# A change to a kernel

A Trainium2 kernel in Tile. Each change is traced through the code before it is run; then its result is given, and at the end why.

## The inputs

From the reference program:

~~~python
D_MODEL = 1024
BATCH = 1
SEQ = 512
DEPTH = 2
ATTN_HEADS_PER_GROUP = 8
ATTN_HEAD_DIM = 128
ATTN_WINDOWS = (128, 512, 2048)
ATTN_DILATIONS = (1, 4, 16)
N_ATTN_GROUPS = 3
ATTN_BLOCK = 128
ROPE_THETA = 500000.0
ROPE_DIM = ATTN_HEAD_DIM // 4
ATTN_QKV_WIDTH = N_ATTN_GROUPS * 3 * ATTN_HEADS_PER_GROUP * ATTN_HEAD_DIM
ATTN_OUT_WIDTH = ATTN_HEADS_PER_GROUP * ATTN_HEAD_DIM
SSM_EXPAND = 2
SSM_D_INNER = SSM_EXPAND * D_MODEL
SSM_HEAD_DIM = 64
SSM_HEADS = SSM_D_INNER // SSM_HEAD_DIM
SSM_STATE = 128
SSM_GROUPS = 8
SSM_CONV = 4
SSM_CHUNK = 128
SSM_CONV_DIM = SSM_D_INNER + 2 * SSM_GROUPS * SSM_STATE
SSM_IN_WIDTH = SSM_D_INNER + SSM_CONV_DIM + SSM_HEADS
D_FF = 2816
FFN_CONV = 3
NORM_EPS = 1e-5
kernel_name = "hybrid_dilated_attn_mamba2_convffn"
_drawn_inputs = setup_inputs
def setup_inputs(seed: int = 0) -> dict:
    key = jax.random.key(seed)
    ks = jax.random.split(key, 20)
    n_attn = (DEPTH + 1) // 2
    n_ssm = DEPTH // 2
    f32 = jnp.float32
    def nrm(k, shape, scale):
        return jax.random.normal(k, shape, dtype=f32) * scale
    u = jax.random.uniform(ks[7], (n_ssm, SSM_HEADS), dtype=f32)
    dt0 = jnp.exp(u * (math.log(0.1) - math.log(0.001)) + math.log(0.001))
    dt0 = jnp.maximum(dt0, 1e-4)
    dt_bias = dt0 + jnp.log(-jnp.expm1(-dt0))
    a_log = jnp.log(jax.random.uniform(ks[8], (n_ssm, SSM_HEADS), dtype=f32, minval=1.0, maxval=16.0))
    return {
        "x": nrm(ks[0], (BATCH, SEQ, D_MODEL), 1.0),
        "mix_norm_w": 1.0 + nrm(ks[1], (DEPTH, D_MODEL), 0.02),
        "attn_w_qkv": nrm(ks[2], (n_attn, D_MODEL, ATTN_QKV_WIDTH), D_MODEL ** -0.5),
        "attn_w_o": nrm(ks[3], (n_attn, ATTN_OUT_WIDTH, D_MODEL), ATTN_OUT_WIDTH ** -0.5),
        "ssm_w_in": nrm(ks[4], (n_ssm, D_MODEL, SSM_IN_WIDTH), D_MODEL ** -0.5),
        "ssm_conv_w": nrm(ks[5], (n_ssm, SSM_CONV, SSM_CONV_DIM), SSM_CONV ** -0.5),
        "ssm_conv_b": nrm(ks[6], (n_ssm, SSM_CONV_DIM), 0.01),
        "ssm_dt_bias": dt_bias,
        "ssm_a_log": a_log,
        "ssm_d": 1.0 + nrm(ks[9], (n_ssm, SSM_HEADS), 0.1),
        "ssm_norm_w": 1.0 + nrm(ks[10], (n_ssm, SSM_D_INNER), 0.02),
        "ssm_w_out": nrm(ks[11], (n_ssm, SSM_D_INNER, D_MODEL), SSM_D_INNER ** -0.5),
        "ffn_norm_w": 1.0 + nrm(ks[12], (DEPTH, D_MODEL), 0.02),
        "ffn_w_up": nrm(ks[13], (DEPTH, D_MODEL, 2 * D_FF), D_MODEL ** -0.5),
        "ffn_conv_w": nrm(ks[14], (DEPTH, FFN_CONV, 2 * D_FF), FFN_CONV ** -0.5),
        "ffn_conv_b": nrm(ks[15], (DEPTH, 2 * D_FF), 0.01),
        "ffn_w_down": nrm(ks[16], (DEPTH, D_FF, D_MODEL), D_FF ** -0.5),
        "final_norm_w": 1.0 + nrm(ks[17], (D_MODEL,), 0.02),
    }
def setup_inputs(seed=0):
    import zlib
    import numpy as np
    out = dict(_drawn_inputs(seed))
    spreads = {}
    factors = {'ssm_conv_b': 5.482, 'ssm_norm_w': 4.131, 'ffn_conv_b': 5.106, 'final_norm_w': 2.876}
    for name, (base, spread) in spreads.items():
        noise = np.random.default_rng([zlib.crc32(name.encode()), seed]).standard_normal(out[name].shape)
        drawn = base * np.exp(spread * noise) if base else spread * noise
        out[name] = __import__('jax').numpy.asarray(drawn.astype(out[name].dtype))
    for name, factor in factors.items():
        out[name] = (out[name] * factor).astype(out[name].dtype)
    return out
~~~

## The kernel

This version passes the check below.

~~~python
import math
from contextlib import ExitStack, nullcontext
import numpy as np
import concourse.bass as bass
import concourse.tile as tile
from concourse import mybir
from concourse._compat import with_exitstack
F32 = mybir.dt.float32
F32R = mybir.dt.float32r
AF = mybir.ActivationFunctionType
ALU = mybir.AluOpType
P = 128
S = 512
D = 1024
KD = D // P
DFF = 2816
NFF = DFF // P
NH = 8
NG = 3
DIL = 4
HD = 128
ROPE = 32
THETA = 500000.0
NSH = 32
NSG = 8
NCH = S // P
EPS = 1e-5
NEG = -1e30
FF_PARTS = ((0, 8), (8, 8), (16, 6))
C_MIX = 0
C_FFN = C_MIX + 2 * KD
C_FIN = C_FFN + 2 * KD
C_GN = C_FIN + KD
C_SCW = C_GN + 16
C_SCB = C_SCW + 32 * 4
C_FCW = C_SCB + 32
C_FCB = C_FCW + 2 * 44 * 3
C_DSK = C_FCB + 2 * 44
C_DTB = C_DSK + 16
C_ALG = C_DTB + NSH
C_END = C_ALG + NSH
SWAP = [(i + 16) % 32 for i in range(32)]
@with_exitstack
def trunk(ctx: ExitStack, tc: tile.TileContext, A, out):
    nc = tc.nc
    V, SC, G, T = nc.vector, nc.scalar, nc.gpsimd, nc.tensor
    dma = nc.sync.dma_start
    cp = ctx.enter_context(tc.tile_pool(name="cp", bufs=1))
    wr = ctx.enter_context(tc.tile_pool(name="wr", bufs=4))
    wh = ctx.enter_context(tc.tile_pool(name="wh", bufs=5))
    k2 = ctx.enter_context(tc.tile_pool(name="k2", bufs=2))
    sm = ctx.enter_context(tc.tile_pool(name="sm", bufs=4))
    ps = ctx.enter_context(tc.tile_pool(name="ps", bufs=3, space=bass.MemoryType.PSUM))
    att = tc.tile_pool(name="att", bufs=2)
    s3 = att.__enter__()
    def mm_bank(name):
        return ps.tile([P, 512], F32, tag="mm", name=name, bufs=3)
    def aux_bank(name):
        return ps.tile([P, 512], F32, tag="aux", name=name, bufs=3)
    def side_bank(name):
        return ps.tile([P, 512], F32, tag="side", name=name, bufs=2)
    def t2(name, tag, bufs, pool=k2, dtype=F32):
        return pool.tile([P, 512], dtype, tag=tag, name=name, bufs=bufs)
    kept = []
    def high_low(name):
        high = t2(f"{name}h", "high", 8, dtype=F32R)
        if not kept:
            k2.tile([P, 32], F32, tag="gap3", name="gap3", bufs=1)
        kept.append(name)
        return high, t2(f"{name}l", "low", 8, dtype=F32R)
    par = cp.tile([P, C_END], F32, tag="par", name="par")
    ident = cp.tile([P, P], F32, tag="ident", name="ident")
    tri = cp.tile([P, P], F32, tag="tri", name="tri")
    ones = cp.tile([P, P], F32, tag="ones", name="ones")
    mhalf = cp.tile([P, 4], F32, tag="mhalf", name="mhalf")
    rcol = cp.tile([P, 4], F32, tag="rcol", name="rcol")
    xh = [cp.tile([P, S], F32R, tag=f"xh{k}", name=f"xh{k}") for k in range(KD)]
    cp.tile([P, 32], F32, tag="gap1", name="gap1")
    xl = [cp.tile([P, S], F32R, tag=f"xl{k}", name=f"xl{k}") for k in range(KD)]
    rbc = cp.tile([P, S], F32, tag="rbc", name="rbc")
    cp.tile([P, 8], F32, tag="gap", name="gap")
    k2.tile([P, 24], F32, tag="gap2", name="gap2", bufs=1)
    dma(par[:, :C_FFN], A["par"][:, :C_FFN])
    V.memset(ones, 1.0)
    V.memset(mhalf, -0.5)
    SC.copy(rcol, mhalf)
    def col(c):
        return par[:, c : c + 1]
    def load_unit(src, name, n=1024, pieces=1, low=V, at=0):
        raw = wr.tile([P, 1024], F32, tag="raw", name=f"raw_{name}")
        hi, lo = (wh.tile([P, 1088], F32R, tag=t, name=f"{t}_{name}")[:, at : at + 1024] for t in ("hi", "lo"))
        for i in range(pieces):
            s = slice(i * n // pieces, (i + 1) * n // pieces)
            dma(raw[:, s], src[:, s])
            if i < pieces - 1:
                V.tensor_copy(hi[:, s], raw[:, s])
            else:
                SC.copy(hi[:, s], raw[:, s])
            low.tensor_tensor(lo[:, s], raw[:, s], hi.bitcast(F32)[:, s], op=ALU.subtract)
        return hi, lo
    def in_turns(ap):
        return ap.rearrange("p (a b f) -> p b a f", b=4, f=4)
    def long_product(dst, w, x, first, last):
        T.matmul(in_turns(dst), w, in_turns(x), start=first, stop=last)
    def mm3(dst, hi, lo, at, rh, rl, first, last):
        w_h = hi[:, at * P : (at + 1) * P]
        w_l = lo[:, at * P : (at + 1) * P]
        long_product(dst, w_h, rh, first, False)
        long_product(dst, w_h, rl, False, False)
        long_product(dst, w_l, rh, False, last)
    early = {}
    def project(src, name, low=V):
        if name in early:
            return early.pop(name)
        hi, lo = load_unit(src, name, low=low)
        t = mm_bank(name)
        for k in range(KD):
            mm3(t, hi, lo, k, xh[k], xl[k], k == 0, k == KD - 1)
        return t
    def norm_and_project(ssum, srcs):
        units = [(load_unit(src, name), mm_bank(name), name) for src, name in srcs]
        def part(i, ks):
            (hi, lo), t, _ = units[i]
            for k in ks:
                mm3(t, hi, lo, k, xh[k], xl[k], k == 0, k == KD - 1)
        with tc.manual_schedule(engines={mybir.EngineType.PE}):
            part(0, range(KD - 1))
            part(1, range(KD - 1))
            part(0, [KD - 1])
            part(1, [KD - 1])
            inv_rms(ssum, D, rcol)
            part(2, range(5))
            p = along_free(rcol, "rb")
            SC.copy(rbc, p)
            part(2, range(5, KD))
        for _, t, name in units:
            early[name] = t
    def prep(k, src, c_w, ssum):
        split(k, src, c_w)
        square(k, src, ssum)
    def split(k, src, c_w):
        SC.activation(xh[k], src, AF.Copy, scale=col(c_w + k))
        V.scalar_tensor_tensor(
            xl[k], src, col(c_w + k), xh[k].bitcast(F32), op0=ALU.mult, op1=ALU.subtract
        )
    def square(k, src, ssum, add=G):
        if k == 0:
            SC.activation(ssum, src, AF.Square)
        else:
            sq = t2("sq", "sq", 2)[:, : src.shape[-1]]
            SC.activation(sq, src, AF.Square)
            add.tensor_tensor(ssum, ssum, sq, op=ALU.add)
    def inv_rms(ssum, n, r, more=None, bank=aux_bank):
        p = bank("ss")
        cn = r.shape[-1]
        parts = [ssum] if more is None else [ssum, more]
        for i, part in enumerate(parts):
            for j in range(cn):
                T.matmul(
                    p[:, j : j + 1], part[:, j * P : (j + 1) * P], ones[:, 0:1], start=i == 0 and j == 0,
                    stop=i == len(parts) - 1 and j == cn - 1, skip_group_check=True,
                )
        ms = sm.tile([P, 4], F32, tag="ms", name="ms")
        mean = V.tensor_scalar(ms[:, :cn], p[:, 0:cn], 1.0 / n, EPS, op0=ALU.mult, op1=ALU.add)
        G.tensor_tensor(r, ms[:, :cn], mhalf[:, :cn], op=ALU.pow)
        return mean
    def along_free(r, name, bank=aux_bank):
        p = bank(name)
        for j in range(r.shape[-1]):
            T.matmul(
                p[:, j * P : (j + 1) * P], r[:, j : j + 1].to_broadcast([P, P]), ident,
                start=True, stop=True,
            )
        return p
    def down(n, load, ms, operand, kn, done, width=512, depth=1, late=False):
        held = []
        def finish():
            m, p, hi, lo, at = held.pop(0)
            mm3(p, hi, lo, at + kn - 1, *operand(kn - 1), kn == 1, True)
            done(m, p)
        for m in ms:
            hi, lo, at = load(m)
            p = mm_bank(f"{n}{m}")[:, :width]
            for c in range(kn - 1):
                if late and m == 2 and c == 3:
                    finish()
                    finish()
                mm3(p, hi, lo, at + c, *operand(c), c == 0, False)
            if len(held) == depth and not (late and m == 1):
                finish()
            held.append((m, p, hi, lo, at))
        while held:
            finish()
    vt = {}
    def v_steps(g, half, pieces=1):
        state = {}
        n = f"v{g}{half}"
        def load(u):
            if u not in state:
                state[u] = load_unit(A["wv"][((g - 1) * 2 + half) * 4 + u], f"{n}{u}", pieces=pieces, at=48)
            return state[u]
        def step(u, bs=(0, 1)):
            if u == 0:
                state["p"] = [mm_bank(f"{n}{j}") for j in range(3)] + [aux_bank(f"{n}3")]
            hi, lo = load(u)
            for j in range(4):
                js = slice(j * P, (j + 1) * P)
                for b in bs:
                    k = 2 * u + b
                    cs = slice(b * 512, (b + 1) * 512)
                    p = state["p"][j]
                    long_product(p, xh[k][:, js], hi[:, cs], k == 0, False)
                    long_product(p, xl[k][:, js], hi[:, cs], False, False)
                    long_product(p, xh[k][:, js], lo[:, cs], False, k == KD - 1)
            if u == 3 and bs[-1]:
                tiles = []
                for j in range(4):
                    v = t2(f"{n}_{j}", "v", 12, s3)
                    SC.activation(v, state["p"][j], AF.Copy, scale=rcol[:, j : j + 1])
                    tiles.append(v)
                vt[g, half] = tiles
        return load, [lambda *bs, u=u: step(u, *bs) for u in range(4)]
    ssum = t2("ssum", "ssum", 2)
    xps = []
    load, first = v_steps(1, 0, 2)
    warm = side_bank("warm")
    for _ in range(11):
        T.matmul(warm[:, 0:P], ones, ones, start=True, stop=True)
    with tc.manual_schedule(engines={mybir.EngineType.SP}):
        for k in range(KD):
            xp = t2(f"xp{k}", "v", 12, s3)
            dma(xp, A["xp"][k])
            split(k, xp, C_MIX)
            xps.append(xp)
            if k % 2 == 0:
                load(k // 2)
            elif k < 7:
                first[k // 2]()
        dma(ident, A["ident"])
        dma(par[:, C_FFN:], A["par"][:, C_FFN:])
    for k, xp in enumerate(xps):
        square(k, xp, ssum, V)
    load2, second = v_steps(2, 0)
    with tc.manual_schedule(engines={mybir.EngineType.PE}):
        first[3]((0,))
        with tc.manual_schedule(engines={mybir.EngineType.DVE}):
            inv_rms(ssum, D, rcol)
            load2(0)
        first[3]((1,))
        rb = along_free(rcol, "rb")
    SC.copy(rbc, rb)
    cr = t2("cr", "cr", 1, s3)
    sr = t2("sr", "sr", 1, s3)
    dma(cr, A["ropec"])
    dma(sr[0:ROPE, :], A["ropes"])
    mask = s3.tile([P, 512], F32, tag="mask", name="mask", bufs=1)
    dma(mask, A["mask"])
    V.tensor_tensor(cr, cr, rbc, op=ALU.mult)
    V.tensor_tensor(sr[0:ROPE, :], sr[0:ROPE, :], rbc[0:ROPE, :], op=ALU.mult)
    dma(tri, A["tri"])
    for f in second:
        f()
    qk, v0 = {}, {}
    def in_blocks(ap):
        return ap.rearrange("p (n r l) -> p r n l", n=4, r=DIL)
    def by_residue(ap):
        return ap.rearrange("p (r n l) -> p r n l", n=4, r=DIL)
    def qk_step(h, g, c):
        n = f"qk{h}{g}{c}"
        p = project(A["wqk"][h * 7 + 2 * g + c], n)
        t = t2(n, "qk", 10, s3)
        at, of = (in_blocks, by_residue) if g == 0 else ((lambda ap: ap),) * 2
        V.tensor_tensor(at(t), of(p), of(cr), op=ALU.mult)
        rot = t2("rot" + n, "rot", 2, s3)
        R = slice(0, ROPE)
        V.stream_shuffle(rot[R, :], p[R, :], SWAP)
        G.tensor_tensor(rot[R, :], rot[R, :], sr[R, :], op=ALU.mult)
        G.tensor_tensor(at(t)[R], at(t)[R], of(rot)[R], op=ALU.add)
        qk[h, g, c] = t
    def v0_step(h):
        n = f"v0{h}"
        p = project(A["wqk"][h * 7 + 6], n)
        t = t2("t" + n, "vt", 1, s3)
        V.tensor_tensor(in_blocks(t), by_residue(p), by_residue(rbc), op=ALU.mult)
        pv = aux_bank("pv")
        for j in range(4):
            T.transpose(pv[:, j * P : (j + 1) * P], t[:, j * P : (j + 1) * P], ident)
        v0[h] = t2(n, "v0", 2, s3)
        SC.copy(v0[h], pv)
    def qk_steps(h):
        steps = [lambda g=g, c=c: qk_step(h, g, c) for g in range(NG) for c in range(2)]
        return steps + [lambda: v0_step(h)]
    scale = HD ** -0.5
    oh, ol = [], []
    def attend(h):
        q, kk = ([qk[h, g, c] for g in range(NG)] for c in range(2))
        half = h // 4
        es = slice(h % 4 * P, (h % 4 + 1) * P)
        prs, pts = {}, {}
        own = sm.tile([P, 3, 2, 4], F32, tag="own", name="own", bufs=2)
        oth = sm.tile([P, 2, 2, 4], F32, tag="oth", name="oth", bufs=2)
        neg = sm.tile([P, 2, 4], F32, tag="neg", name="neg", bufs=2)
        def scores(i0):
            for i in (i0, i0 + 1):
                sc = side_bank("sc")
                ii = slice(i * P, (i + 1) * P)
                k0 = P if i == 0 else 0
                T.matmul(sc[:, k0:256], q[0][:, ii], kk[0][:, i * P - P + k0 : (i + 1) * P], start=True, stop=True)
                T.matmul(sc[:, 256:384], q[1][:, ii], kk[1][:, ii], start=True, stop=True)
                T.matmul(sc[:, 384:512], q[2][:, ii], kk[2][:, ii], start=True, stop=True)
                pr = t2("pr", "pr", 7, s3)
                prs[i] = pr
                for w, cs in enumerate((slice(k0, 256), slice(256, 512))):
                    V.tensor_tensor_reduce(
                        out=pr[:, cs], in0=sc[:, cs], in1=mask[:, cs], scale=1.0, scalar=NEG * 2,
                        op0=ALU.add, op1=ALU.max, accum_out=own[:, w, 0, i : i + 1],
                    )
                V.tensor_scalar(neg[:, :, i], own[:, 0:2, 0, i], -scale, None, op0=ALU.mult)
                for w, cs in enumerate((slice(k0, 256), slice(256, 512))):
                    SC.activation(
                        pr[:, cs], pr[:, cs], AF.Exp, bias=neg[:, w, i : i + 1], scale=scale,
                        accum_out=own[:, w, 1, i : i + 1],
                    )
        def join():
            V.tensor_copy(own[:, 2], own[:, 0])
            for a in range(4):
                for b in range(4):
                    V.tensor_copy(oth[32 * b : 32 * b + 32, :, :, a], own[32 * a : 32 * a + 32, 1:3, :, b])
            w = sm.tile([P, 5, 2, 4], F32, tag="join", name="join", bufs=2)
            top, ex, f = w[:, 0], w[:, 1:3], w[:, 3]
            V.tensor_tensor(top, own[:, 0:2, 0], oth[:, :, 0], op=ALU.max)
            V.tensor_tensor(ex[:, 0], own[:, 0:2, 0], top, op=ALU.subtract)
            V.tensor_tensor(ex[:, 1], oth[:, :, 0], top, op=ALU.subtract)
            SC.activation(ex, ex, AF.Exp, scale=scale)
            V.tensor_tensor(f, own[:, 0:2, 1], ex[:, 0], op=ALU.mult)
            V.tensor_tensor(top, oth[:, :, 1], ex[:, 1], op=ALU.mult)
            V.tensor_tensor(f, f, top, op=ALU.add)
            V.reciprocal(f, f)
            V.tensor_tensor(w[:, 4], ex[:, 0], f, op=ALU.mult)
            return w[:, 4]
        def by_key(i):
            k0 = P if i == 0 else 0
            pr = prs[i]
            for w, cs in enumerate((slice(k0, 256), slice(256, 512))):
                V.tensor_scalar(pr[:, cs], pr[:, cs], share[:, w, i : i + 1], None, op0=ALU.mult)
            pp = aux_bank("pp")
            for b in range(k0 // P, 4):
                T.transpose(pp[:, b * P : (b + 1) * P], pr[:, b * P : (b + 1) * P], ident)
            pt = t2("pt", "pt", 4, s3)
            SC.copy(pt[:, k0:], pp[:, k0:])
            pts[i] = pt
        def values(i):
            ii = slice(i * P, (i + 1) * P)
            for b in range(max(i - 1, 0), i + 1):
                T.matmul(
                    po[:, ii], v0[h][:, b * P : (b + 1) * P], pts[i][:, (b - i + 1) * P : (b - i + 2) * P],
                    start=b == max(i - 1, 0), stop=b == i,
                )
            for g in (1, 2):
                T.matmul(
                    pg[:, ii], vt[g, half][i][:, es],
                    pts[i][:, (g + 1) * P : (g + 2) * P], start=g == 1, stop=g == 2,
                )
        scores(0)
        yield
        scores(2)
        yield
        share = join()
        yield
        by_key(0)
        by_key(1)
        yield
        po, pg = aux_bank(f"po{h}"), aux_bank(f"pg{h}")
        values(0)
        by_key(2)
        values(1)
        by_key(3)
        yield
        values(2)
        values(3)
        o = t2(f"o{h}", "o", 1, s3)
        SC.copy(in_blocks(o), by_residue(pg))
        V.tensor_tensor(o, o, po, op=ALU.add)
        o_h, o_l = high_low(f"o{h}")
        SC.copy(o_h, o)
        V.tensor_tensor(o_l, o, o_h.bitcast(F32), op=ALU.subtract)
        oh.append(o_h)
        ol.append(o_l)
    def weave(core, shares, fill):
        cost = [getattr(f, "products", 24) for f in fill]
        done = 0
        for i in range(len(shares)):
            next(core, None)
            while done < len(fill) and sum(cost[:done]) * sum(shares) < sum(cost) * sum(shares[: i + 1]):
                fill[done]()
                done += 1
    wo_held = {}
    def wo_first(m):
        hi, lo = load_unit(A["wo"][m], f"wo{m}")
        p = mm_bank(f"wo{m}") if m < 3 or m > 4 else (aux_bank, side_bank)[m - 3](f"wo{m}")
        for h in range(NH - 1):
            mm3(p, hi, lo, h, oh[h], ol[h], h == 0, False)
        wo_held[m] = (hi, lo, p)
    for f in qk_steps(0):
        f()
    for h in range(NH):
        if h < NH - 1:
            fill = qk_steps(h + 1)
            if h == NH - 2:
                fill.pop()
        else:
            fill = qk_steps(h)[-1:] + [lambda m=m: wo_first(m) for m in range(3)]
        core = attend(h)
        weave(core, [1] * (DIL + 1), fill if h == NH - 1 else fill[:-1])
        with tc.manual_schedule(engines={mybir.EngineType.PE}):
            next(core, None)
            if h == NH - 1:
                wo_first(3)
                wo_first(4)
        if h < NH - 1:
            fill[-1]()
        if h == 3:
            for f in v_steps(1, 1)[1] + v_steps(2, 1)[1]:
                f()
    att.__exit__(None, None, None)
    lp = ctx.enter_context(tc.tile_pool(name="lp", bufs=1, reuse_waits="tile"))
    xr = [lp.tile([P, S], F32, tag=f"xr{k}", name=f"xr{k}") for k in range(KD)]
    for k in range(KD):
        dma(xr[k], A["xt"][k])
    def natural(ap):
        return ap.rearrange("p (n l r) -> p n r l", n=4, r=DIL)
    ssum = t2("ssum1", "ssum", 2)
    for m in range(KD):
        if m not in wo_held:
            wo_first(m)
        hi, lo, p = wo_held[m]
        mm3(p, hi, lo, NH - 1, oh[-1], ol[-1], False, True)
        V.tensor_tensor(
            natural(xr[m]), natural(xr[m]), p.rearrange("p (n r l) -> p n r l", n=4, r=DIL),
            op=ALU.add
        )
        prep(m, xr[m], C_FFN, ssum)
    def conv(dst, src, c_w, c_b, taps):
        SC.activation(dst, src, AF.Identity, bias=col(c_b), scale=col(c_w + taps - 1))
        for j in range(1, taps):
            V.scalar_tensor_tensor(
                dst[:, j:], src[:, : S - j], col(c_w + taps - 1 - j), dst[:, j:],
                op0=ALU.mult, op1=ALU.add,
            )
    def ffn(layer, done):
        for part, (c0, cn) in enumerate(FF_PARTS):
            gh, gl = [], []
            for c in range(c0, c0 + cn):
                ab = []
                for gu in range(2):
                    i = 2 * c + gu
                    n = f"u{layer}_{i}"
                    p = project(A["wup"][layer * 44 + i], n)
                    us = t2("us" + n, "us", 3, lp)
                    V.tensor_tensor(us, p, rbc, op=ALU.mult)
                    a = t2("a" + n, "a", 13, lp)
                    conv(a, us, C_FCW + (layer * 44 + i) * 3, C_FCB + layer * 44 + i, 3)
                    ab.append(a)
                SC.activation(ab[0], ab[0], AF.Silu)
                by = V if layer == 1 and c == NFF - 1 else G
                by.tensor_tensor(ab[1], ab[0], ab[1], op=ALU.mult)
                g_h, g_l = high_low(f"g{c}")
                SC.copy(g_h, ab[1])
                by.tensor_tensor(g_l, ab[1], g_h.bitcast(F32), op=ALU.subtract)
                gh.append(g_h)
                gl.append(g_l)
            n = cn * P
            def load(m):
                i = (layer * len(FF_PARTS) + part) * KD + m
                return (*load_unit(A["wdn"][i][:, :n], f"wd{i}", n), 0)
            def add(m, p):
                V.tensor_tensor(xr[m], xr[m], p, op=ALU.add)
                if part == len(FF_PARTS) - 1:
                    done(m)
            if layer == 1 and part == len(FF_PARTS) - 1:
                finish(load, lambda c: (gh[c], gl[c]), cn)
                return
            with tc.manual_schedule(engines={mybir.EngineType.PE}):
                down(f"wd{layer}{part}", load, range(KD), lambda c: (gh[c], gl[c]), cn, add, late=True)
    def up_first(layer):
        return [(A["wup"][layer * 44 + i], f"u{layer}_{i}") for i in range(3)]
    norm_and_project(ssum, up_first(0))
    ssum_a = t2("ssum2", "ssum", 2)
    ffn(0, lambda m: prep(m, xr[m], C_MIX + KD, ssum_a))
    norm_and_project(ssum_a, [(A["wdt"], "wdt"), (A["win"][0], "xs00"), (A["win"][2], "b0")])
    def b3(ap, n):
        return ap.unsqueeze(3).to_broadcast([ap.shape[0], ap.shape[1], ap.shape[2], n])
    c3 = lambda ap: ap.rearrange("p (c h) -> p c h", c=NCH)
    def cst(name):
        return lp.tile([P, P], F32, tag=name, name=name)
    dtt, adt, acs, dec, cdec = (cst(n) for n in ("dtt", "adt", "acs", "dec", "cdec"))
    rows = tc.dram_tile([NSH, S], F32, name="rows")
    dt3, dec3, cd3 = c3(dtt), c3(dec), c3(cdec)
    def decay_rates():
        p = project(A["wdt"], "wdt")
        draw = t2("draw", "us", 3, lp)
        V.tensor_tensor(draw[0:NSH, :], p[0:NSH, :], rbc[0:NSH, :], op=ALU.mult)
        pd = aux_bank("pd")
        for j in range(NCH):
            T.transpose(pd[:, j * NSH : (j + 1) * NSH], draw[0:NSH, j * P : (j + 1) * P], ident[0:NSH, 0:NSH])
        yield
        w = [t2("dtw", "tmp", 2, lp) for _ in range(2)]
        z, e, s1, sq1 = (w[0][:, i * P : (i + 1) * P] for i in range(4))
        po1, alg = (w[1][:, i * P : (i + 1) * P] for i in range(2))
        V.tensor_tensor(
            c3(z), c3(pd[:, 0:P]), par[:, C_DTB : C_DTB + NSH].unsqueeze(1).to_broadcast([P, NCH, NSH]),
            op=ALU.add,
        )
        V.scalar_tensor_tensor(e, z, -1.0, z, op0=ALU.mult, op1=ALU.max)
        SC.activation(e, e, AF.Exp, scale=-1.0)
        V.tensor_scalar(s1, e, 2.0, None, op0=ALU.add)
        V.reciprocal(s1, s1)
        V.tensor_tensor(s1, s1, e, op=ALU.mult)
        V.tensor_tensor(sq1, s1, s1, op=ALU.mult)
        V.tensor_scalar(po1, sq1, 1.0 / 17, None, op0=ALU.mult)
        for i in range(7, 0, -1):
            V.scalar_tensor_tensor(po1, po1, 1.0 / (2 * i + 1), sq1, op0=ALU.add, op1=ALU.mult)
        V.scalar_tensor_tensor(po1, po1, 1.0, s1, op0=ALU.add, op1=ALU.mult)
        V.tensor_scalar(z, z, 0.0, None, op0=ALU.max)
        V.scalar_tensor_tensor(dtt, po1, 2.0, z, op0=ALU.mult, op1=ALU.add)
        SC.activation(alg[:, 0:NSH], par[:, C_ALG : C_ALG + NSH], AF.Exp)
        V.scalar_tensor_tensor(
            c3(adt), c3(dtt), -1.0, alg[:, 0:NSH].unsqueeze(1).to_broadcast([P, NCH, NSH]),
            op0=ALU.mult, op1=ALU.mult,
        )
        yield
        pa = aux_bank("pa")
        T.matmul(pa[:, 0:P], tri, adt, start=True, stop=True)
        T.matmul(pa[:, P : 2 * P], ones, adt, start=True, stop=True)
        V.tensor_copy(acs, pa[:, 0:P])
        V.tensor_tensor(dec, pa[:, P : 2 * P], acs, op=ALU.subtract)
        SC.activation(dec, dec, AF.Exp)
        SC.activation(cdec, pa[:, P : 2 * P], AF.Exp)
        pr_ = aux_bank("prow")
        for c in range(NCH):
            T.matmul(pr_[0:NSH, c * P : (c + 1) * P], adt[:, c * NSH : (c + 1) * NSH], tri, start=True, stop=True)
        ar = t2("ar", "us", 3, lp)
        V.tensor_copy(ar[0:NSH, :], pr_[0:NSH, :])
        dma(rows, ar[0:NSH, :])
    latest = {}
    def queued(name):
        return tc.issue_after(latest.pop(name).ins) if name in latest else nullcontext()
    def ssm_tile(i, c_conv, name):
        p = project(A["win"][i], name, V if c_conv is not None else G)
        us = t2("us" + name, *(("a", 13) if c_conv is None else ("us", 3)), lp)
        with queued("mean"):
            V.tensor_tensor(us, p, rbc, op=ALU.mult)
        if c_conv is None:
            with queued("decay"):
                latest["gate"] = SC.activation(us, us, AF.Silu)
            return us
        a = t2("a" + name, "a", 13, lp)
        conv(a, us, C_SCW + c_conv * 4, C_SCB + c_conv, 4)
        with queued("decay"):
            SC.activation(a, a, AF.Silu)
        return a
    def project_group(g, d):
        i = 6 * g
        return [
            lambda: d.update(x0=ssm_tile(i, 2 * g, f"xs{g}0")),
            lambda: d.update(b=ssm_tile(i + 2, 16 + g, f"b{g}")),
            lambda: d.update(c=ssm_tile(i + 3, 24 + g, f"c{g}")),
            lambda: d.update(x1=ssm_tile(i + 1, 2 * g + 1, f"xs{g}1")),
            lambda: d.update(z0=ssm_tile(i + 4, None, f"z{g}0")),
            lambda: d.update(z1=ssm_tile(i + 5, None, f"z{g}1")),
        ]
    two = lambda ap: ap.rearrange("p (h e) -> p h e", h=2)
    v4 = lambda ap, n=NCH: ap.rearrange("p (c h e) -> p c h e", c=n, h=2)
    def scan_group(g, d, ys):
        bt, ct, xs = d["b"], d["c"], (d["x0"], d["x1"])
        heads = [slice(4 * g + 2 * x, 4 * g + 2 * x + 2) for x in range(2)]
        xdt, xdd, prev, ee, lm = [], [], [], [], []
        def by_token(x):
            px = aux_bank("px")
            for c in range(NCH):
                T.transpose(px[:, c * P : (c + 1) * P], xs[x][:, c * P : (c + 1) * P], ident)
            t, u = t2("xdt", "xdt", 2, lp), t2("xdd", "tmp", 2, lp)
            V.tensor_tensor(v4(t), v4(px), b3(dt3[:, :, heads[x]], 64), op=ALU.mult)
            G.tensor_tensor(
                v4(u[:, 0:384], 3), v4(t[:, 0:384], 3), b3(dec3[:, 0:3, heads[x]], 64), op=ALU.mult
            )
            xdt.append(t)
            xdd.append(u)
        def states(x):
            pst = aux_bank("pst")
            for c in range(3):
                cs = slice(c * P, (c + 1) * P)
                T.matmul(pst[:, cs], btok[:, cs], xdd[x][:, cs], start=True, stop=True)
            t = t2("prev", "prev", 2, lp)
            SC.copy(t[:, 0:P], pst[:, 0:P])
            for c in range(1, 3):
                now, was = slice(c * P, (c + 1) * P), slice((c - 1) * P, c * P)
                V.tensor_tensor(
                    two(t[:, now]), two(t[:, was]),
                    cd3[:, c, heads[x]].unsqueeze(2).to_broadcast([P, 2, 64]), op=ALU.mult,
                )
                V.tensor_tensor(t[:, now], t[:, now], pst[:, now], op=ALU.add)
            prev.append(t)
        def decays():
            for x in range(2):
                ee.append(t2("ee", "ee", 2, lp))
                for hp in range(2):
                    t = t2("lm", "lm", 4, lp)
                    dma(t, rows[heads[x].start + hp : heads[x].start + hp + 1, :].to_broadcast([P, S]))
                    lm.append(t)
            with queued("gate"):
                for i, t in enumerate(lm):
                    half = slice(i % 2 * 64, (i % 2 + 1) * 64)
                    SC.activation(ee[i // 2][half, P:512], t[half, P:512], AF.Exp)
            for i, t in enumerate(lm):
                for c in range(NCH):
                    cs = slice(c * P, (c + 1) * P)
                    at = c * NSH + heads[0].start + i
                    V.tensor_scalar(t[:, cs], t[:, cs], acs[:, at : at + 1], 0.0, op0=ALU.subtract, op1=ALU.min)
                latest["decay"] = SC.activation(t, t, AF.Exp)
        def products(x):
            py, pf = (side_bank("py"), side_bank("pf")) if x == 0 else (aux_bank("py"), aux_bank("pf"))
            for c in range(NCH):
                cs = slice(c * P, (c + 1) * P)
                for hp in (1, 0):
                    T.matmul(
                        py[hp * 64 : (hp + 1) * 64, cs],
                        xdt[x][:, c * P + hp * 64 : c * P + (hp + 1) * 64], lm[2 * x + hp][:, cs],
                        start=True, stop=True,
                    )
            def carried():
                for c in reversed(range(1, NCH)):
                    T.matmul(
                        pf[:, c * P : (c + 1) * P], prev[x][:, (c - 1) * P : c * P],
                        ct[:, c * P : (c + 1) * P], start=True, stop=True,
                    )
                return py, pf
            return carried
        def outputs(x, py, pf):
            yt = t2("yt", "yt", 2, lp)
            V.tensor_tensor(ee[x][:, P:512], ee[x][:, P:512], pf[:, P:512], op=ALU.mult)
            V.scalar_tensor_tensor(
                yt, xs[x], col(C_DSK + 2 * g + x), py, op0=ALU.mult, op1=ALU.add
            )
            V.tensor_tensor(yt[:, P:512], yt[:, P:512], ee[x][:, P:512], op=ALU.add)
            V.tensor_tensor(yt, yt, d[f"z{x}"], op=ALU.mult)
            sq = t2("gsq", "sq", 2)
            SC.activation(sq, yt, AF.Square)
            return yt, sq
        decays()
        yield
        by_token(0)
        pb = aux_bank("pb")
        for c in range(3):
            T.transpose(pb[:, c * P : (c + 1) * P], bt[:, c * P : (c + 1) * P], ident)
        btok = t2("btok", "btok", 1, lp)
        SC.copy(btok[:, 0:384], pb[:, 0:384])
        by_token(1)
        pc = side_bank("pc")
        for c in range(NCH):
            cs = slice(c * P, (c + 1) * P)
            T.matmul(pc[:, cs], bt[:, cs], ct[:, cs], start=True, stop=True)
        cb = t2("cb", "cb", 1, lp)
        V.tensor_tensor(
            cb.rearrange("p (c i) -> p c i", c=NCH), pc.rearrange("p (c i) -> p c i", c=NCH),
            tri.unsqueeze(1).to_broadcast([P, NCH, P]), op=ALU.mult,
        )
        yield
        for x in range(2):
            states(x)
        for t in lm:
            G.tensor_tensor(t, t, cb, op=ALU.mult)
        yield
        carried = [products(x) for x in range(2)]
        (y0, sq0), (y1, sq1) = (outputs(x, *banks) for x, banks in enumerate([f() for f in carried]))
        V.tensor_tensor(sq0, sq0, sq1, op=ALU.add)
        yield
        rg = sm.tile([P, 4], F32, tag="rg", name="rg")
        latest["mean"] = inv_rms(sq0, 2 * P, rg, bank=side_bank)
        yield
        prg = along_free(rg, "prg")
        for x, y in enumerate((y0, y1)):
            V.scalar_tensor_tensor(y, y, col(C_GN + 2 * g + x), prg, op0=ALU.mult, op1=ALU.mult)
            ys.append(high_low(f"y{g}{x}"))
            SC.copy(ys[-1][0], y)
        for y, (y_h, y_l) in zip((y0, y1), ys[-2:]):
            V.tensor_tensor(y_l, y, y_h.bitcast(F32), op=ALU.subtract)
    ssum_b = t2("ssum3", "ssum", 2)
    def write_groups(gs, ys):
        units = {}
        def load(i):
            if i not in units:
                units[i] = [load_unit(A["wso"][2 * g + i], f"wso{g}{i}") for g in gs]
        def step(m):
            i, at = divmod(m, 4)
            load(i)
            p = mm_bank(f"wso{gs[0]}{m}")
            n = 2 * len(gs)
            for c in range(n):
                hi, lo = units[i][c // 2]
                mm3(p, hi, lo, at * 2 + c % 2, *ys[2 * gs[0] + c], c == 0, c == n - 1)
            with queued("mean"):
                V.tensor_tensor(xr[m], xr[m], p, op=ALU.add)
            if gs[-1] == NSG - 1:
                prep(m, xr[m], C_FFN + KD, ssum_b)
        def timed(m):
            f = lambda: step(m)
            f.products = 6 * len(gs)
            return f
        return load, [timed(m) for m in range(KD)]
    ys = []
    tiles = [{} for _ in range(NSG)]
    ahead = [project_group(g, tiles[g]) for g in range(NSG)]
    w01, w23, w4, w56 = (write_groups(gs, ys)[1] for gs in ([0, 1], [2, 3], [4], [5, 6]))
    scans = [scan_group(g, tiles[g], ys) for g in range(NSG)]
    def behind(g):
        for i in range(3):
            late = g in (1, 2)
            if late and i == 2:
                next(scans[g - 1], None)
            next(scans[g])
            if g and i == (1 if late else 0) or g > 2 and i == 1:
                next(scans[g - 1], None)
            yield
    def between(g):
        if g < NSG - 1:
            x0, b, c, x1, z0, z1 = ahead[g + 1]
        if g < NSG - 3:
            after = ahead[g + 2][0]
            return [
                [[b, c], [x1, z0], [z1, after]],
                [[b, c], [x1, z0], [z1, after]],
                [[b, c], [x1, z0], [z1, after, *w01[:2]]],
                [[b, w01[2], c], [x1, w01[3], z0], [z1, after, *w01[4:6]]],
                [[b, w01[6], c], [x1, w01[7], z0], [z1, after, *w23[:2]]],
            ][g]
        if g == NSG - 3:
            return [b, w23[2], c], [x1, w23[3], z0], [z1, *w23[4:6]]
        if g == NSG - 2:
            return [x0, b], [c, x1], [z0, *w23[6:]]
        return [*w4[:4], ahead[g][5]], [*w4[4:], *w56[:2]], w56[2:4]
    def groups():
        decays = decay_rates()
        next(decays)
        for i, f in enumerate(ahead[0]):
            f()
            if i == 1:
                next(decays)
        next(decays, None)
        ahead[1][0]()
        next(scans[0])
        for g in range(NSG):
            for i, (_, fill) in enumerate(zip(behind(g), between(g))):
                for j, f in enumerate(fill):
                    f()
                    if i == 2 and j == 0 and g < NSG - 1:
                        next(scans[g + 1])
    def last_rows():
        scan = scans[-1]
        load7, w7 = write_groups([7], ys)
        next(scan)
        w56[4]()
        load7(0)
        load7(1)
        units = []
        def unit(i):
            name = f"u1_{i}"
            units.append((
                load_unit(A["wup"][44 + i], name), side_bank(name) if i in (1, 2) else mm_bank(name), name
            ))
        def part(i, *ks):
            if i == len(units):
                unit(i)
            (hi, lo), t, _ = units[i]
            for k in ks:
                mm3(t, hi, lo, k, xh[k], xl[k], k == 0, k == KD - 1)
        unit(0)
        with tc.manual_schedule(engines={mybir.EngineType.DVE, mybir.EngineType.Activation}):
            next(scan, None)
            for m in range(5, KD):
                w56[m]()
        for m in range(5):
            w7[m]()
        part(0, 0)
        w7[5]()
        part(0, 1)
        part(1, 0)
        w7[6]()
        part(0, 2)
        part(1, 1)
        part(2, 0)
        w7[7]()
        for k in range(3, KD + 2):
            for i in range(3):
                if k - i < 5:
                    part(i, k - i)
        for k in range(5, KD):
            for i in range(3):
                part(i, k)
        inv_rms(ssum_b, D, rcol)
        part(3, *range(4))
        p = along_free(rcol, "rb")
        SC.copy(rbc, p)
        part(3, *range(4, KD))
        for _, t, name in units:
            early[name] = t
    with tc.manual_schedule(engines={mybir.EngineType.PE}):
        groups()
        last_rows()
    def finish(load, operand, cn):
        for hf in range(2):
            ts = slice(hf * 256, (hf + 1) * 256)
            ssum = t2(f"ssum4{hf}", "ssum", 2)[:, 0:256]
            last = {}
            def add(m, p):
                x = xr[m][:, ts]
                V.tensor_tensor(x, x, p, op=ALU.add)
                if m < KD - 1:
                    square(m, x, ssum)
                else:
                    last["sq"] = t2("sq", "sq", 2)[:, 0:256]
                    SC.activation(last["sq"], x, AF.Square)
                w = t2(f"xw{m}", "a", 13, lp)[:, 0:256]
                SC.activation(w, x, AF.Copy, scale=col(C_FIN + m))
                last[m] = w
            down(f"wz{hf}", load, range(KD), lambda c: [t[:, ts] for t in operand(c)], cn, add, 256, 2 - hf)
            rc = sm.tile([P, 2], F32, tag="rc", name="rc", bufs=2)
            inv_rms(ssum, D, rc, last["sq"])
            p = along_free(rc, "rb")[:, 0:256]
            SC.copy(rbc[:, ts], p)
            for k in range(0, KD, 2):
                ot = t2("ot", "high", 8)
                for i in range(2):
                    o = ot[:, i * 256 : (i + 1) * 256]
                    if k + i in (1, 4, 7):
                        G.tensor_tensor(o, last[k + i], rbc[:, ts], op=ALU.mult)
                    else:
                        V.tensor_tensor(o, last[k + i], p, op=ALU.mult)
                queue = nc.sync if k % 4 == 0 else nc.scalar
                queue.dma_start(out[k : k + 2, :, ts].rearrange("k p t -> p k t"), ot.rearrange("p (k t) -> p k t", k=2))
    ffn(1, None)
def _constants():
    f = np.float32
    t = (np.arange(S).reshape(P, DIL).T).reshape(-1)
    half = ROPE // 2
    inv = (f(THETA) ** (-np.arange(0, ROPE, 2, dtype=f) / f(ROPE))).astype(f)
    ang = (t.astype(f)[:, None] * inv[None, :]).astype(f)
    c, s = np.cos(ang).T.astype(f), np.sin(ang).T.astype(f)
    ropec = np.ones((P, S), f)
    ropec[:half], ropec[half:ROPE] = c, c
    ropes = np.concatenate([-s, s], 0).astype(f)
    l = np.arange(P)
    here = l % 32 * DIL + l // 32
    mask = np.full((P, 512), NEG, f)
    for b in range(2):
        d = here[:, None] - (here[None, :] + (b - 1) * P)
        mask[:, b * P : (b + 1) * P][(d >= 0) & (d <= 128)] = 0
    d = l[:, None] - l[None, :]
    mask[:, 256:384][d >= 0] = 0
    mask[:, 384:512][(d >= 0) & (d % 4 == 0)] = 0
    tri = (l[:, None] <= l[None, :]).astype(f)
    return {
        "ropec": ropec, "ropes": ropes, "mask": mask, "ident": np.eye(P, dtype=f),
        "tri": tri,
    }
def _cols(a):
    return np.asarray(a).reshape(-1, P).T
def _layout(i):
    a = {k: np.asarray(v) for k, v in i.items()}
    f = np.float32
    xt = a["x"].reshape(S, D).T
    xp = xt.reshape(D, P, DIL).transpose(0, 2, 1).reshape(KD, P, S)
    w = {"xt": xt.reshape(KD, P, S), "xp": xp}
    qkv = a["attn_w_qkv"][0].reshape(KD, P, NG, 3, NH, HD)
    qk = qkv[:, :, :, :2].transpose(4, 2, 3, 1, 0, 5).reshape(NH, 6, P, D)
    v0 = qkv[:, :, 0, 2].transpose(2, 1, 0, 3).reshape(NH, 1, P, D)
    w["wqk"] = np.concatenate([qk, v0], 1).reshape(56, P, D)
    w["wv"] = (
        qkv[:, :, 1:, 2].reshape(4, 2, P, 2, 2, 512).transpose(3, 4, 0, 2, 1, 5).reshape(16, P, D)
    )
    w["wo"] = a["attn_w_o"][0].reshape(NH, P, KD, P).transpose(2, 1, 0, 3).reshape(KD, P, D)
    w["wup"] = (
        a["ffn_w_up"].reshape(2, KD, P, 2, NFF, P).transpose(0, 4, 3, 2, 1, 5).reshape(88, P, D)
    )
    dn = a["ffn_w_down"].reshape(2, NFF, P, KD, P)
    wdn = np.zeros((2, len(FF_PARTS), KD, P, 8, P), f)
    for part, (c0, cn) in enumerate(FF_PARTS):
        wdn[:, part, :, :, :cn] = dn[:, c0 : c0 + cn].transpose(0, 3, 2, 1, 4)
    w["wdn"] = wdn.reshape(-1, P, 1024)
    win = a["ssm_w_in"][0]
    tiles = win[:, : 48 * P].reshape(KD, P, 48, P).transpose(2, 1, 0, 3).reshape(48, P, D)
    order = []
    for g in range(NSG):
        order += [16 + 2 * g, 17 + 2 * g, 32 + g, 40 + g, 2 * g, 2 * g + 1]
    w["win"] = tiles[order]
    wdt = np.zeros((KD, P, P), f)
    wdt[:, :, :NSH] = win[:, 48 * P :].reshape(KD, P, NSH)
    w["wdt"] = wdt.transpose(1, 0, 2).reshape(P, D)
    w["wso"] = (
        a["ssm_w_out"][0].reshape(NSG, 2, P, 2, 4, P).transpose(0, 3, 2, 4, 1, 5).reshape(16, P, D)
    )
    par = np.zeros((P, C_END), f)
    par[:, C_MIX:C_FFN] = _cols(a["mix_norm_w"])
    par[:, C_FFN:C_FIN] = _cols(a["ffn_norm_w"])
    par[:, C_FIN:C_GN] = _cols(a["final_norm_w"])
    par[:, C_GN:C_SCW] = _cols(a["ssm_norm_w"])
    par[:, C_SCW:C_SCB] = a["ssm_conv_w"][0].reshape(4, 32, P).transpose(2, 1, 0).reshape(P, -1)
    par[:, C_SCB:C_FCW] = _cols(a["ssm_conv_b"])
    fo = lambda t: t.reshape(t.shape[:-1] + (2, NFF, P))
    par[:, C_FCW:C_FCB] = fo(a["ffn_conv_w"]).transpose(4, 0, 3, 2, 1).reshape(P, -1)
    par[:, C_FCB:C_DSK] = fo(a["ffn_conv_b"]).transpose(3, 0, 2, 1).reshape(P, -1)
    par[:, C_DSK:C_DTB] = _cols(np.repeat(a["ssm_d"][0], 64))
    par[:, C_DTB:C_ALG] = a["ssm_dt_bias"]
    par[:, C_ALG:C_END] = a["ssm_a_log"]
    w["par"] = par
    return w
def kernel(**inputs):
    import concourse.bacc as bacc
    from concourse.bass_utils import run_bass_kernel_spmd
    arrays = {**_layout(inputs), **_constants()}
    nc = bacc.Bacc("TRN2", target_bir_lowering=False, num_devices=1, dynamic_dma_scratch_size=1024)
    feed, aps = {}, {}
    for name, a in arrays.items():
        a = np.ascontiguousarray(a)
        feed[f"in_{name}"] = a
        aps[name] = nc.dram_tensor(f"in_{name}", a.shape, mybir.dt.from_np(a.dtype), kind="ExternalInput").ap()
    out = nc.dram_tensor("out", (KD, P, S), F32, kind="ExternalOutput").ap()
    with tile.TileContext(nc, schedule_with_timeline_sim=True) as tc:
        trunk(tc, aps, out)
    r = run_bass_kernel_spmd(nc, [feed], core_ids=[0])
    return np.ascontiguousarray(np.asarray(r.results[0]["out"]).reshape(D, S).T).reshape(1, S, D)
~~~

## The check

Each version is built for the chip and then run in the instruction-level simulator with its race detector on. The run must end, and the outputs must be finite and agree with the reference within bounds. A version can fail by a data race, a semaphore race, a deadlock, NaN or inf, wrong values, a read of memory that it has not written, or a refusal by the build. The simulator fills memory that was never written with NaN and refuses most reads of bytes that still belong to an earlier tile. Tile gives a tile its slot at its first write; tiles of one tag take their slots in the order in which the code first writes them, while other ready work may be reordered; a deadlock over slots is found when the kernel is built.

## Change 1, to the kernel above

~~~diff
--- before.py
+++ after.py
@@ -118,11 +118,14 @@
             mm3(t, hi, lo, k, xh[k], xl[k], k == 0, k == KD - 1)
         return t
     def norm_and_project(ssum, srcs):
-        units = [(load_unit(src, name), mm_bank(name), name) for src, name in srcs]
+        units = [(load_steps() if name == "wdt" else load_unit(src, name), mm_bank(name), name) for src, name in srcs]
         def part(i, ks):
-            (hi, lo), t, _ = units[i]
+            (hi, lo), t, name = units[i]
             for k in ks:
-                mm3(t, hi, lo, k, xh[k], xl[k], k == 0, k == KD - 1)
+                if name == "wdt":
+                    steps_products(t, hi, k)
+                else:
+                    mm3(t, hi, lo, k, xh[k], xl[k], k == 0, k == KD - 1)
         with tc.manual_schedule(engines={mybir.EngineType.PE}):
             part(0, range(KD - 1))
             part(1, range(KD - 1))
@@ -135,6 +138,18 @@
             part(2, range(5, KD))
         for _, t, name in units:
             early[name] = t
+    def load_steps():
+        raw = wr.tile([P, 1024], F32, tag="raw", name="raw_wdt")[:, : KD * NSH]
+        both = wh.tile([P, 1088], F32R, tag="hi", name="hi_wdt")[:, : 2 * KD * NSH]
+        dma(raw, A["wdt"])
+        raw3, both4 = raw.rearrange("p (k h) -> p k h", k=KD), both.rearrange("p (k b h) -> p k b h", k=KD, b=2)
+        SC.copy(both4[:, :, 0], raw3)
+        V.tensor_tensor(both4[:, :, 1], raw3, both4[:, :, 0].bitcast(F32), op=ALU.subtract)
+        return both, None
+    def steps_products(dst, both, k):
+        w = both[:, k * 2 * NSH : (k + 1) * 2 * NSH]
+        long_product(dst[0 : 2 * NSH, :], w, xh[k], k == 0, False)
+        long_product(dst[0 : 2 * NSH, :], w, xl[k], False, k == KD - 1)
     def prep(k, src, c_w, ssum):
         split(k, src, c_w)
         square(k, src, ssum)
@@ -487,22 +502,27 @@
     norm_and_project(ssum, up_first(0))
     ssum_a = t2("ssum2", "ssum", 2)
     ffn(0, lambda m: prep(m, xr[m], C_MIX + KD, ssum_a))
-    norm_and_project(ssum_a, [(A["wdt"], "wdt"), (A["win"][0], "xs00"), (A["win"][2], "b0")])
+    norm_and_project(ssum_a, [(A["win"][0], "xs00"), (A["wdt"], "wdt"), (A["win"][2], "b0")])
     def b3(ap, n):
         return ap.unsqueeze(3).to_broadcast([ap.shape[0], ap.shape[1], ap.shape[2], n])
     c3 = lambda ap: ap.rearrange("p (c h) -> p c h", c=NCH)
     def cst(name):
         return lp.tile([P, P], F32, tag=name, name=name)
-    dtt, adt, acs, dec, cdec = (cst(n) for n in ("dtt", "adt", "acs", "dec", "cdec"))
+    dtt, adt, nacs, dec, cdec = (cst(n) for n in ("dtt", "adt", "nacs", "dec", "cdec"))
     rows = tc.dram_tile([NSH, S], F32, name="rows")
-    dt3, dec3, cd3 = c3(dtt), c3(dec), c3(cdec)
+    dt3, dec3 = c3(dtt), c3(dec)
     def decay_rates():
-        p = project(A["wdt"], "wdt")
+        p = early.pop("wdt")
         draw = t2("draw", "us", 3, lp)
-        V.tensor_tensor(draw[0:NSH, :], p[0:NSH, :], rbc[0:NSH, :], op=ALU.mult)
+        R = slice(0, 2 * NSH)
+        V.tensor_tensor(draw[R, :], p[R, :], rbc[R, :], op=ALU.mult)
+        both = t2("both", "tmp", 2, lp)[R, 0:NSH]
+        V.tensor_tensor(both, ident[R, 0:NSH], ident[R, NSH : 2 * NSH], op=ALU.add)
         pd = aux_bank("pd")
         for j in range(NCH):
-            T.transpose(pd[:, j * NSH : (j + 1) * NSH], draw[0:NSH, j * P : (j + 1) * P], ident[0:NSH, 0:NSH])
+            T.matmul(
+                pd[:, j * NSH : (j + 1) * NSH], draw[R, j * P : (j + 1) * P], both, start=True, stop=True
+            )
         yield
         w = [t2("dtw", "tmp", 2, lp) for _ in range(2)]
         z, e, s1, sq1 = (w[0][:, i * P : (i + 1) * P] for i in range(4))
@@ -532,8 +552,8 @@
         pa = aux_bank("pa")
         T.matmul(pa[:, 0:P], tri, adt, start=True, stop=True)
         T.matmul(pa[:, P : 2 * P], ones, adt, start=True, stop=True)
-        V.tensor_copy(acs, pa[:, 0:P])
-        V.tensor_tensor(dec, pa[:, P : 2 * P], acs, op=ALU.subtract)
+        V.tensor_scalar(nacs, pa[:, 0:P], -1.0, None, op0=ALU.mult)
+        V.tensor_tensor(dec, pa[:, P : 2 * P], nacs, op=ALU.add)
         SC.activation(dec, dec, AF.Exp)
         SC.activation(cdec, pa[:, P : 2 * P], AF.Exp)
         pr_ = aux_bank("prow")
@@ -569,7 +589,6 @@
             lambda: d.update(z0=ssm_tile(i + 4, None, f"z{g}0")),
             lambda: d.update(z1=ssm_tile(i + 5, None, f"z{g}1")),
         ]
-    two = lambda ap: ap.rearrange("p (h e) -> p h e", h=2)
     v4 = lambda ap, n=NCH: ap.rearrange("p (c h e) -> p c h e", c=n, h=2)
     def scan_group(g, d, ys):
         bt, ct, xs = d["b"], d["c"], (d["x0"], d["x1"])
@@ -595,11 +614,12 @@
             SC.copy(t[:, 0:P], pst[:, 0:P])
             for c in range(1, 3):
                 now, was = slice(c * P, (c + 1) * P), slice((c - 1) * P, c * P)
-                V.tensor_tensor(
-                    two(t[:, now]), two(t[:, was]),
-                    cd3[:, c, heads[x]].unsqueeze(2).to_broadcast([P, 2, 64]), op=ALU.mult,
-                )
-                V.tensor_tensor(t[:, now], t[:, now], pst[:, now], op=ALU.add)
+                for hp in range(2):
+                    h, at = slice(hp * 64, (hp + 1) * 64), c * NSH + heads[x].start + hp
+                    V.scalar_tensor_tensor(
+                        t[:, now][:, h], t[:, was][:, h], cdec[:, at : at + 1], pst[:, now][:, h],
+                        op0=ALU.mult, op1=ALU.add,
+                    )
             prev.append(t)
         def decays():
             for x in range(2):
@@ -616,8 +636,7 @@
                 for c in range(NCH):
                     cs = slice(c * P, (c + 1) * P)
                     at = c * NSH + heads[0].start + i
-                    V.tensor_scalar(t[:, cs], t[:, cs], acs[:, at : at + 1], 0.0, op0=ALU.subtract, op1=ALU.min)
-                latest["decay"] = SC.activation(t, t, AF.Exp)
+                    latest["decay"] = SC.activation(t[:, cs], t[:, cs], AF.Exp, bias=nacs[:, at : at + 1])
         def products(x):
             py, pf = (side_bank("py"), side_bank("pf")) if x == 0 else (aux_bank("py"), aux_bank("pf"))
             for c in range(NCH):
@@ -669,7 +688,7 @@
         for x in range(2):
             states(x)
         for t in lm:
-            G.tensor_tensor(t, t, cb, op=ALU.mult)
+            V.scalar_tensor_tensor(t, t, 1.0, cb, op0=ALU.min, op1=ALU.mult)
         yield
         carried = [products(x) for x in range(2)]
         (y0, sq0), (y1, sq1) = (outputs(x, *banks) for x, banks in enumerate([f() for f in carried]))
@@ -893,9 +912,7 @@
     for g in range(NSG):
         order += [16 + 2 * g, 17 + 2 * g, 32 + g, 40 + g, 2 * g, 2 * g + 1]
     w["win"] = tiles[order]
-    wdt = np.zeros((KD, P, P), f)
-    wdt[:, :, :NSH] = win[:, 48 * P :].reshape(KD, P, NSH)
-    w["wdt"] = wdt.transpose(1, 0, 2).reshape(P, D)
+    w["wdt"] = win[:, 48 * P :].reshape(KD, P, NSH).transpose(1, 0, 2).reshape(P, KD * NSH)
     w["wso"] = (
         a["ssm_w_out"][0].reshape(NSG, 2, P, 2, 4, P).transpose(0, 3, 2, 4, 1, 5).reshape(16, P, D)
     )
~~~

### Trace

1. The hunks, in order.
 - `norm_and_project`: the unit named `wdt` comes from `load_steps` and uses `steps_products`; it touches an `mm` bank.
 - `load_steps`/`steps_products`: one `raw` slot, one `hi` slot, no `lo` slot; 64 rows of the bank.
 - The call order becomes `xs00`, `wdt`, `b0`.
 - `acs` becomes `nacs`; `cd3` goes.
 - `decay_rates`: 64-row `draw`, new tile `both` under tag `tmp`, four matmuls replace four transposes.
 - `nacs` is written negated and `dec` is formed by addition.
 - `two` goes.
 - `states`: one fused VectorE instruction per 64 columns replaces two per chunk.
 - `decays`: Exp with bias `nacs`, no clamp before it.
 - `lm` multiply: GpSimd to VectorE, with `min` 1.0.
 - `_layout`: `wdt` becomes [128, 256].

2. Names. `load_steps` is defined after `norm_and_project` but before its first call. Later uses of `acs`, `cd3`, `two`: `acs` was read only in the replaced `V.tensor_scalar` and in `dec`; `cd3` and `two` only in the replaced block of `states`. None is left. `early.pop("wdt")` follows the call that fills `early`, so the name exists.

3. Shapes of the load. The projection width is 2048+4096+32 = 6176 = 48·128+32, so `win[:, 48 * P :]` is [1024, 32] and the host array is [128, 256]. `raw` is cut to `KD * NSH` = 256 columns, all filled by the DMA. `both` has 512 columns of the 1088-wide slot. With `"p (k b h) -> p k b h"`, `both4[:, :, 0]` and `both4[:, :, 1]` fill every one of the 512. Each k block is 32 high columns, then 32 low. For k=0 the stationary operand is columns 0:64, for k=4 256:320, for k=7 448:512: all written.

4. Products. Rows 0–31 gather high·(xh+xl), rows 32–63 low·(xh+xl); the old code lacked only the low·low term, so this is no less precise. `start` is set at k=0 with `xh`, `stop` at k=7 with `xl`. Could the shorter output leave stale accumulation bits? The Trainium skill's page on PSUM says the first matmul clears the whole bank over the quadrants it writes, here quadrants 0 and 1, exactly those read by `p[R, :]`. Rows 64 and up are never read from this tile.

5. PE order and `mm` banks. Three units hold three `mm` banks: `xs00`, `wdt`, `b0`. In `groups()`, `next(decays)` reads `wdt`; `ahead[0][0]` and `[1]` read the other two before `c0` needs a bank. VectorE frees each with a multiply by `rbc`, which depends on `along_free` issued before `part(2, range(5, KD))`. No later PE instruction is needed to free them, so the PE order holds no cycle.

6. The recombination. `both` = `ident[R, 0:32]` + `ident[R, 32:64]`: row r<32 has a one at column r from the first term, row 32+r one at column r from the second. Both inputs start at partition 0. `draw[R, j*P:(j+1)*P]` is [64, 128], `both` [64, 32], output [128, 32] at column 32j; j=0..3 fills `pd[:, 0:128]`. The matmul sums high and low rows. `draw` and `both` are F32, as in the other F32 matmuls.

7. Tag `tmp`, two slots. First writes: `both`, `w[0]` (by `z`), `w[1]` (by `po1`), then `xdd`. `w[1]` needs `both` released, after the four `pd` matmuls. Do these wait on `w[1]`? They need only `draw` and `both`, and `z` itself already reads `pd`. The chain goes one way; no deadlock.

8. `nacs` and `dec`. `nacs` = −cumulative sum; `dec` = total + `nacs`, the old difference. `adt` and `rows` are unchanged. Each VectorE instruction here has one PSUM tensor input.

9. `states`. For c=1, x=0, hp=1 of group 0: `at` = 32+0+1 = 33, the column that `cd3[:, 1, 1]` named. For group 7, c=2, x=1, hp=1: `at` = 64+30+1 = 95 < 128. `t·cdec + pst` has input 0 in SBUF, the scalar in SBUF, input 1 in PSUM: one PSUM tensor, legal. Chunk 2 reads chunk 1 written by VectorE just before; Tile tracks that dependence.

10. Decay matrices. `t` holds the sum at token i along the free dim, `nacs` the negated sum at token j per partition: Exp(a_i − a_j), the old argument without the clamp at zero. The `ee` Exps read raw `t` before the in-place Exps; both are on ScalarE, and Tile records the read-before-write. `latest["decay"]` ends on the last chunk of the last tile, so `issue_after` gets an instruction already issued.

11. Can Exp overflow? For i<j the argument is positive, up to the decay over 127 tokens. With A up to 16, dt0 up to 0.1 and a unit-variance projection raising the mean of dt about 1.6-fold, the sum can be near 300; over 88.7 is expected for several of the 32 heads. So infinity in `lm` is nearly certain. What reads it? Only `V.scalar_tensor_tensor(t, t, 1.0, cb, op0=ALU.min, op1=ALU.mult)`: min(inf, 1) = 1, before the multiply by `cb`, which `tri` makes zero at i<j. So 1·0 = 0, not inf·0. For i≥j the argument is ≤0 up to rounding, and `min` gives the old clamp. Values agree and the infinity does not reach an output. Whether the simulator itself refuses an infinite intermediate is not shown; the stated demand is finite outputs, while a check along the way would end the run here. This stays open.

12. `products` reads `lm` after the VectorE write, in the same generator order; `cb` was written in the previous step. Moving from GpSimd to VectorE removes no explicit wait, since Tile derives them all. The operands `t` and `cb` both start at partition 0.

13. Space. No SBUF tag grows; `nacs` replaces `acs`, and `both` and `load_steps` use existing tags.

14. Weighing. Arithmetic, shapes, slots and PE order close. The riskiest new access is the unclamped Exp, closed for values by `op0=ALU.min` ahead of the multiply. The only live failure is a refusal of infinity on the way. The forecast is a pass, with E the main alternative.

Verdict before the run: it passes the check (chance of passing: 60 in 100).

### Result

The version produced NaN or inf.

~~~text
NonfiniteError: dt.float32@lm_9892_set:[[512, 128], [1, 128]]_acted has 2775 nonfinite elements, 16.937255859375%
~~~

## Trying a fix

Step 11 found this and left only the refusal open. The message names one 128-column Exp output of an `lm` tile: 2775 of 128·128 elements, 16.94%, are nonfinite. `op0=ALU.min` comes too late; the argument must be clamped at zero before Exp, as the original did.

~~~diff
--- before.py
+++ after.py
@@ -637,5 +637,6 @@
                     cs = slice(c * P, (c + 1) * P)
                     at = c * NSH + heads[0].start + i
-                    latest["decay"] = SC.activation(t[:, cs], t[:, cs], AF.Exp, bias=nacs[:, at : at + 1])
+                    V.tensor_scalar(t[:, cs], t[:, cs], nacs[:, at : at + 1], 0.0, op0=ALU.add, op1=ALU.min)
+                latest["decay"] = SC.activation(t, t, AF.Exp)
         def products(x):
             py, pf = (side_bank("py"), side_bank("pf")) if x == 0 else (aux_bank("py"), aux_bank("pf"))
~~~

Adding `nacs` equals subtracting the old `acs`, and the minimum with zero bounds every Exp result by 1. The later `op0=ALU.min` becomes harmless, and `tri` still zeroes i<j. `dec`, `cdec` and `ee` exponentiate sums that are nonpositive up to rounding. No tile or slot is added; Tile orders the in-place accesses. The remaining risk is a fault after the first scan's decays, which the early stop could have hidden; it looks small. Chance of passing: 93 in 100.

The patched version passed the check.

The run confirms that clamping before Exp removes the infinity, and the whole patched version passed; it was not run on a chip. The patch cures the fault. It gives up Exp's `bias=nacs[:, at : at + 1]` and puts sixteen VectorE instructions per group back before four whole-tile Exps. The later `op0=ALU.min` is kept but is now redundant. No other printed place needs mending.

## Why change 1 failed

The printed check lists "NaN or inf" as a failure without limiting it to the outputs, and the run shows that an infinity on the way fails. The passing kernel was protected by `op0=ALU.subtract, op1=ALU.min` ahead of its Exp.

On a chip the value would likely be harmless (not run): the Trainium skill says VectorE computes in fp32, so `min` with 1.0 gives 1, times a zero of `cb`.

The trace in hindsight. Step 11 was sound up to its close, which left open the point that decided the run. It derived the infinity, called it nearly certain, and then wrote "Whether the simulator itself refuses an infinite intermediate is not shown". It cited only the demand for finite outputs; the check's wider wording should have weighed against a pass. The step judged the data flow into the output, where `op0=ALU.min` does save the values, and left the check along the way open. Step 14 then ranked a refusal of that infinity below a pass and called the Exp "closed for values".

Recounted, the other steps' figures stand: 256 columns, 64 rows, columns 33 and 95. The trace named no second fault, and the patched version, which keeps the rest of the change, showed none.

To carry over. When a clamp is moved from before an Exp to after it, bound the Exp's argument over every element, the masked ones included: under a check that rejects infinities on the way, a later `min` or mask is too late.
